# A change to a kernel

A Trainium2 kernel in raw Bass. Each change is traced through the code before it is run; then its result is given, and at the end why.

## The inputs

From the reference program:

~~~python
D_MODEL = 1024
BATCH = 1
SEQ = 256
DEPTH = 2
N_MIXERS = 4
RMS_EPS = 1e-6
LN_EPS = 1e-5
MLA_HEADS = 16
MLA_Q_RANK = 384
MLA_KV_RANK = 256
MLA_NOPE = 64
MLA_ROPE = 32
MLA_V = 64
ROPE_BASE = 10000.0
Q_BLOCK = 128
LRU_WIDTH = D_MODEL
LRU_HEADS = 8
LRU_HEAD_DIM = LRU_WIDTH // LRU_HEADS
CONV_WIDTH = 4
LRU_C = 8.0
POOL_WINDOWS = (2, 4, 8, 16)
POOL_GROUP = D_MODEL // len(POOL_WINDOWS)
GMLP_WIDTH = D_MODEL
GMLP_GROUPS = 4
GMLP_GROUP_DIM = GMLP_WIDTH // GMLP_GROUPS
GMLP_CHUNK = 128
D_FF = 3584
N_EXPERTS = 8
TOP_K = 2
MOE_BLOCK = 256
kernel_name = "hybrid_interleaved_mla_rglru_pool_gmlp_moe"
~~~

The reference program's inputs, by name, type and shape:

~~~text
x: float32 [1, 256, 1024]
positions: int32 [1, 256]
norm_mix: float32 [2, 1024]
norm_ffn: float32 [2, 1024]
norm_final: float32 [1024]
mla_w_in: float32 [1, 1024, 672]
mla_q_norm: float32 [1, 384]
mla_kv_norm: float32 [1, 256]
mla_w_uq: float32 [1, 384, 1536]
mla_w_ukv: float32 [1, 256, 2048]
mla_w_o: float32 [1, 1024, 1024]
lru_w_in: float32 [1, 1024, 2048]
lru_conv_w: float32 [1, 4, 1024]
lru_conv_b: float32 [1, 1024]
lru_w_a: float32 [1, 8, 128, 128]
lru_b_a: float32 [1, 1024]
lru_w_x: float32 [1, 8, 128, 128]
lru_b_x: float32 [1, 1024]
lru_lam: float32 [1, 1024]
lru_w_out: float32 [1, 1024, 1024]
pool_w_grp: float32 [0, 4, 256, 256]
pool_scale: float32 [0, 1024]
gmlp_w_in: float32 [0, 1024, 2048]
gmlp_ln_g: float32 [0, 1024]
gmlp_ln_b: float32 [0, 1024]
gmlp_w_s: float32 [0, 4, 128, 128]
gmlp_b_s: float32 [0, 4, 128]
gmlp_w_out: float32 [0, 1024, 1024]
ffn_w_gate: float32 [1, 1024, 3584]
ffn_w_up: float32 [1, 1024, 3584]
ffn_w_down: float32 [1, 3584, 1024]
moe_w_router: float32 [1, 1024, 8]
moe_w_gate: float32 [1, 8, 1024, 3584]
moe_w_up: float32 [1, 8, 1024, 3584]
moe_w_down: float32 [1, 8, 3584, 1024]
~~~

## The kernel

This version passes the check below. Parts that the changes do not touch are left out, as marked.

~~~python
from contextlib import ExitStack
import numpy as np
import concourse.bass as bass
from concourse import mybir
F32 = mybir.dt.float32
F32R = mybir.dt.float32r
BF16 = mybir.dt.bfloat16
I32 = mybir.dt.int32
ALU = mybir.AluOpType
ACT = mybir.ActivationFunctionType
AX = mybir.AxisListType.X
P = 128
BANK = 512
# ... lines 14 to 16 left out
def trunk(nc, x, positions, norm_mix, norm_ffn, norm_final, mla_w_in, mla_q_norm, mla_kv_norm,
# ... lines 18 to 20 left out
    T, D = x.shape[1], x.shape[2]
    TT, KT = T // P, D // P
# ... lines 23 to 35 left out
    SLOTS = 6
    RING = 16
    UNIT = 2048
    CONV = lru_conv_w.shape[1]
    assert T == 256 and D == 1024 and F % BANK == 0 and LAT == 672
    with ExitStack() as ctx:
# ... lines 42 to 60 left out
        psum = ctx.enter_context(nc.psum_tensor("psum", [P, 8, BANK], F32))
        with ExitStack() as s:
            early = sb(s, "early", [P, 3, UNIT], F32)
        with ExitStack() as split:
            w_hi = sb(split, "w_hi", [P, SLOTS, UNIT], F32R)
            w_lo = sb(split, "w_lo", [P, SLOTS, UNIT], F32R)
            with ExitStack() as s:
                gain_mla = sb(s, "gain_mla", [P, D], F32)
                xn_mla = sb(s, "xn_mla", [P, TT, D], F32)
                xTh_mla = sb(s, "xTh_mla", [P, KT, T], F32R)
                xTl_mla = sb(s, "xTl_mla", [P, KT, T], F32R)
# ... lines 72 to 74 left out
            with ExitStack() as s:
                gain_ffn = sb(s, "gain_ffn", [P, D], F32)
                xn_ffn = sb(s, "xn_ffn", [P, TT, D], F32)
                xTh_ffn = sb(s, "xTh_ffn", [P, KT, T], F32R)
                xTl_ffn = sb(s, "xTl_ffn", [P, KT, T], F32R)
# ... lines 80 to 82 left out
            with ExitStack() as s:
                gain_lru = sb(s, "gain_lru", [P, 2 * D], F32)
                xn_lru = sb(s, "xn_lru", [P, TT, D], F32)
                xTh_lru = sb(s, "xTh_lru", [P, KT, T], F32R)
                xTl_lru = sb(s, "xTl_lru", [P, KT, T], F32R)
                with ExitStack() as s2:
                    y_split = sb(s2, "y_split", [P, 2, KT // 2, T], F32R)
                gate_br = sb(s, "gate_br", [P, KT, T], F32)
                x_br = sb(s, "x_br", [P, KT, CONV - 1 + T], F32)
                with ExitStack() as s2:
                    a_sq = sb(s2, "a_sq", [P, KT // 2, T], F32)
                with ExitStack() as s2:
                    y_mid = sb(s2, "y_mid", [P, 2, KT // 4, T], F32R)
                xch = sb(s, "xch", [P, 2, T], F32R)
                xcl = sb(s, "xcl", [P, 2, T], F32R)
                sp_t = sb(s, "sp_t", [P, 8, KT], F32)
        with ExitStack() as s:
            raw_more = sb(s, "raw_more", [P, 2 * SLOTS, UNIT], F32)
            xn_moe = sb(s, "xn_moe", [P, TT, D], F32)
            with ExitStack() as s2:
                xT_moe = sb(s2, "xT_moe", [P, KT, T], F32)
# ... lines 104 to 111 left out
            onehot_T = sb(s, "onehot_T", [SLOT_TOKENS, T], F32)
            before = sb(s, "before", [P, P], F32)
# ... lines 114 to 140 left out
        xT_in = early[:, 2].rearrange("p (k t) -> p k t", t=T)
# ... lines 142 to 163 left out
        decay = gain_lru.rearrange("p (c t) -> p c t", t=T)
        drive = x_br[:, :, CONV - 1:]
        CB, BA, LAM, MOE_GAIN = 32, 40, 56, 64
        states = xn_lru.rearrange("p a (c t) -> p (a c) t", t=T)
        OUT_SPLIT = [(w_hi[:, 2], w_lo[:, 2]), (xTl_lru.rearrange("p k t -> p (k t)"), w_lo[:, 1])]
# ... lines 169 to 171 left out
        used = [sem(f"used{n}") for n in range(SLOTS)]
# ... lines 173 to 178 left out
        def lru_use(n):
            return n % SLOTS, LRU_BASE + n // SLOTS + 1
# ... lines 181 to 200 left out
        xT_hi = sem("xT_hi")
        xT_lo = sem("xT_lo")
# ... lines 203 to 244 left out
        xbr_ps = sem("xbr_ps")
        xbr_copied = sem("xbr_copied")
        gate_ps = sem("gate_ps")
        gate_copied = sem("gate_copied")
# ... lines 249 to 266 left out
        res_ready = sem("res_ready")
# ... lines 268 to 313 left out
        L_X, L_AX, L_G, L_OUT = 0, 4, 5, 9
# ... lines 315 to 325 left out
        def unit(t, s, b):
            return t[:, s, 0:UNIT // b * b].rearrange("p (a b) -> p a b", b=b)
        def load(sp, use, src):
            s, n = use
            if isinstance(n, int) and n == 2 and s < W_UQ:
                sp.wait_ge(used[s], 1)
# ... lines 332 to 336 left out
        def split_hi(act, use, width=UNIT):
            s, n = use
            act.wait_ge(landed[s], n * 16)
            if not isinstance(n, int) or n > 1:
                act.wait_ge(used[s], n - 1)
            act.activation(w_hi[:, s, 0:width], raw[:, s, 0:width], ACT.Copy).then_inc(hi_done[s], 1)
        def split_lo(eng, use, width=UNIT):
            s, n = use
            eng.wait_ge(hi_done[s], n)
            eng.tensor_tensor(w_lo[:, s, 0:width], raw[:, s, 0:width], w_hi[:, s, 0:width].bitcast(F32),
                              ALU.subtract).then_inc(lo_done[s], 1)
        LRU_HALVES = 2 * TT
        LRU_NORMED = 2 + 4
        XT_LRU = 8
        XT_MOE = XT_LRU + LRU_NORMED
# ... lines 352 to 354 left out
        def product(pe, out_ap, terms, start=True, stop=True, marks=(), units=()):
            marks, units = dict(marks), dict(units)
            for n, (sh, sl, mh, ml) in enumerate(terms):
                if n in units:
                    ready(pe, units[n])
                first, last = start and n == 0, stop and n == len(terms) - 1
                lone = dict(skip_group_check=True) if not (start and stop) else {}
                pe.matmul(out_ap, sh, mh, start=first, stop=False, **lone)
                pe.matmul(out_ap, sh, ml, start=False, stop=False, **lone)
                mm = pe.matmul(out_ap, sl, mh, start=False, stop=last, **lone)
                if n in marks:
                    mm.then_inc(marks[n], 1)
        def transpose_tokens(pe, phase, src, tiles=range(2)):
            for t in tiles:
                if phase < 2:
                    pe.wait_ge(xn_ready, TT * (phase - 1) + t + 1)
                for h in range(2):
                    if phase == 2:
                        pe.wait_ge(xn_ready, TT + 2 * t + h + 1)
                    for a in range(4):
                        kt = 4 * h + a
                        mm = pe.transpose(psum[:, 2 * t + h, a * P:(a + 1) * P],
                                          src[:, t, kt * P:(kt + 1) * P], ident[:])
                    mm.then_inc(xT_ps, 1)
        def xT_high(act, phase, dst, tiles=range(2), halves=range(2)):
            for t in tiles:
                for h in halves:
                    act.wait_ge(xT_ps, 4 * phase + 2 * t + h + 1)
                    act.activation(dst[:, 4 * h:4 * h + 4, t * P:(t + 1) * P],
                                   psum[:, 2 * t + h].rearrange("p (a b) -> p a b", b=P),
                                   ACT.Copy).then_inc(xT_hi, 1)
        def xT_low(dve, phase, dst, high, tiles=range(2), halves=range(2)):
            for t in tiles:
                for h in halves:
                    dve.wait_ge(xT_hi, 4 * phase + 2 * t + h + 1)
                    area = (slice(None), slice(4 * h, 4 * h + 4), slice(t * P, (t + 1) * P))
                    dve.tensor_tensor(dst[area], psum[:, 2 * t + h].rearrange("p (a b) -> p a b", b=P),
                                      high[area].bitcast(F32), ALU.subtract).then_inc(xT_lo, 1)
# ... lines 393 to 423 left out
            LAST_USE[None, j, 1] = (at + 17, 1)
        LOADS = sorted((ROUNDS * e + FIRST_USE[u], e, u[0] is None, u[1:], u[0] or 0)
                       for e in range(E) for u in FIRST_USE)
        LOADS = [(e, (None if is_down else m,) + rest) for at, e, is_down, rest, m in LOADS]
        PLACE = {load_: n for n, load_ in enumerate(LOADS)}
        LAPS = len(LOADS) // RING
        assert len(LOADS) == LAPS * RING
        LEAVES = sorted((at % ROUNDS, order, at // ROUNDS, u) for u, (at, order) in LAST_USE.items())
        LEFT = {u: (n + 1, later) for n, (at, order, later, u) in enumerate(LEAVES)}
        UNITS = len(LEAVES)
        FIRST_LEFT = {}
        missing = 0
        for at, order, later, u in LEAVES:
            if later:
                missing += 1
            else:
                FIRST_LEFT[u], missing = 1 + missing, 0
        assert missing == 0
        def leaves(u):
            n, later = LEFT[u]
            return UNITS * later + n
        def ring(n):
            s, part = RING_PLACES[n]
            return raw[:, s] if part == 0 else raw_more[:, s + (part - 1) * SLOTS]
        def before_ring(n):
            s, part = RING_PLACES[n]
            return MOE_BASE[s] if part == 0 else 0
        def weights(e, u, width):
            return ring(PLACE[e, u] % RING).rearrange("p (a b) -> p a b", b=width)
        def gate_up_done(eng, n, m, w):
            eng.wait_ge(freed, n * UNITS + leaves((m, w, 2 * WIDTH[m] - 1)))
        QUARTER_BANK = (2, 3, 5, 6)
        X_TOK_BANK = (7, 4)
        x_tok = a_sq[:, 0:TT]
        BANK_LOGIT, BANK_TOTAL, BANK_RANK, BANK_IDLE = (4, 6), 1, 0, 7
        FIRST_UP = (4, 5, 1)
        BANK_G, BANK_U, BANK_Y, BANK_T = (0, 1), (4, 5), (2, 3), (4, 5)
        MAIN_BANKS = [6, 7, 2, 3, 0, 1]
        LAST_BANKS = [(4, 5), (6, 7)]
        QUARTERS = [slice(32 * n, 32 * (n + 1)) for n in range(4)]
        SLOT_ROWS = slice(0, SLOT_TOKENS)
        ITEMS = [(b, d) for d in range(2) for b in range(BLOCKS)]
        H_BUF = [0, 1, 2, 3, 0, 1, 2]
        FULL = float(SLOT_TOKENS)
        block = ctx.enter_context(nc.Block())
        @block.sync
        def _(sp):
            sp.dma_start(res[:, 0, 0:2 * P], x[0, 0:P, 0:2 * P]).then_inc(x_first, 16)
            for n, (a, count) in enumerate(IN_PIECES):
                sp.dma_start(unit(raw, a // 3, LAT)[:, a % 3:a % 3 + count],
                             row_tiles(mla_w_in[0], a, count)).then_inc(w_in_landed[n], 16)
                if n == 0:
                    sp.dma_start(res[:, 0, 2 * P:D], x[0, 0:P, 2 * P:D]).then_inc(x_in[0], 16)
                if n == len(IN_PIECES) - 2:
                    sp.dma_start(res[:, 1], x[0, P:T]).then_inc(x_in[1], 16)
            for n in range(W_UQ, len(mla_units)):
                load(sp, mla_use(n), mla_units[n])
            for s in range(SLOTS - 1):
                load(sp, (s, FFN_BASE + 1), ffn_v[s // 2][0, s % 2, 0])
            sp.wait_ge(heads_over, 1)
            sp.dma_start(res[:], x[0].rearrange("(t p) d -> p t d", p=P)).then_inc(mix_gain_then_x, 16)
            load(sp, (SLOTS - 1, FFN_BASE + 1), ffn_v[2][0, 1, 0])
            with sp.Fori(1, STEPS) as i:
                for s in range(SLOTS):
                    load(sp, (s, i + FFN_BASE + 1), ffn_v[s // 2][0, s % 2, i])
            for n in range(len(lru_units)):
                s, c = lru_use(n)
# ... lines 491 to 499 left out
            def pass_loads(p):
                for i, (e, u) in enumerate(LOADS):
# ... lines 502 to 511 left out
                    elif part == 0 and s in (lru_use(L_OUT + 2)[0], lru_use(L_OUT + 3)[0]):
                        sp.wait_ge(lo_done[s], MOE_BASE[s])
                    elif part > 0 or MOE_BASE[s] > SPLIT_USES[s]:
                        sp.wait_ge(used[s], MOE_BASE[s] if part == 0 else SPLIT_USES[s])
# ... lines 516 to 533 left out
            for t in range(TT):
                for d in range(2):
                    cols = slice(d * BANK, (d + 1) * BANK)
# ... lines 537 to 540 left out
        def _(pool):
# ... lines 542 to 606 left out
            with pool.Fori(0, STEPS) as i:
                split_lo(pool, (SLOTS - 1, i + FFN_BASE + 1))
# ... lines 609 to 666 left out
        def _(act):
            def copy(dst, src):
                return act.activation(dst, src, ACT.Copy)
# ... lines 670 to 676 left out
            def xT_scaled(t):
                act.wait_ge(cols_ready, 1)
                act.wait_ge(xT_ps, 2 * t + 2)
                for a in range(4, KT):
                    ins = act.activation(xT_in[:, a, t * P:(t + 1) * P], psum[:, 2 * t + 1, (a - 4) * P:(a - 3) * P],
                                         ACT.Copy, scale=gain_col[:, a:a + 1])
                    if a % 2 == 1:
                        ins.then_inc(xT_hi, 1)
            def latents(t):
                act.wait_ge(rstd_ready, t + 1)
                for b in range(2):
                    if t == TT - 1 and b == 1:
                        act.wait_ge(used[mla_use(W_UQ - 1)[0]], 1)
                    else:
                        act.wait_ge(lat_ps, 2 * t + b + 1)
                    act.activation(latent[:, t, b * LAT // 2:(b + 1) * LAT // 2], psum[:, 4 + 2 * t + b, 0:LAT // 2],
                                   ACT.Copy, scale=x_rstd[:, t:t + 1]).then_inc(lat_ready, 1)
# ... lines 694 to 698 left out
            def q_copy(t):
                for b in range(3):
                    if t == TT - 1 and b == 2:
                        act.wait_ge(used[mla_use(W_UKV - 1)[0]], mla_use(W_UKV - 1)[1])
# ... lines 703 to 752 left out
            def o_high(g):
                act.wait_ge(o_ps, g + 1)
                copy(xTh_mla[:, g, :], psum[:, 6 + g % 2, 0:T]).then_inc(o_hi, 1)
# ... lines 756 to 775 left out
            def ffn_step(i, last=False):
# ... lines 777 to 780 left out
                act.wait_ge(used[1], i + FFN_BASE + 1)
# ... lines 782 to 794 left out
            def square_lru(t, b):
                act.wait_ge(res_ready, TT * t + b + 1)
                cols = slice(b * BANK, (b + 1) * BANK)
                act.activation(xn_lru[:, t, cols], res[:, t, cols], ACT.Square, scale=float(D) ** -0.5,
                               accum_out=sumsq[:, b * TT + t:b * TT + t + 1]).then_inc(squared, 1)
            s_ax = lru_use(L_AX)
# ... lines 801 to 803 left out
            xT_high(act, 2, xTh_lru, [0], [0])
            square_lru(1, 1)
            xT_high(act, 2, xTh_lru, [0], [1])
            for g in range(4):
                act.wait_ge(xT_ps, XT_LRU + 2 + g + 1)
                copy(xTh_lru[:, 2 * g:2 * g + 2, P:T], psum[:, QUARTER_BANK[g], 0:2 * P].rearrange("p (a b) -> p a b", b=P)
                     ).then_inc(xT_hi, 1)
            act.wait_ge(wx_landed, 16)
            split_hi(act, s_ax)
            act.wait_ge(xbr_ps, 1)
            copy(x_tok[:, 0], psum[:, X_TOK_BANK[0], 0:2 * P]).then_inc(xbr_copied, 1)
            s_x, n_x = lru_use(L_X)
            act.wait_ge(used[s_x], n_x)
            copy(x_tok[:, 1], psum[:, X_TOK_BANK[1], 0:2 * P]).then_inc(xbr_copied, 1)
            def x_copy(c):
                s, n = lru_use(L_X + c // 2)
                if c < 2:
                    act.wait_ge(xbr_ps, 2)
                elif c % 2 == 0:
                    act.wait_ge(xbr_ps, c // 2 + 2)
                else:
                    act.wait_ge(used[s], n)
                copy(x_br[:, c, CONV - 1:], psum[:, QUARTER_BANK[c] if c < 2 else c % 2, 0:T]).then_inc(xbr_copied, 1)
# ... lines 827 to 829 left out
                act.activation(states[:, c], x_br[:, c, 0:T], ACT.Identity, scale=par[:, c:c + 1],
# ... lines 831 to 836 left out
            def sigmoids(c):
                if c < KT - 1:
                    act.wait_ge(ri_ps, c + 1)
                else:
                    act.wait_ge(used[s_ax[0]], s_ax[1])
                for g, dst in enumerate([decay[:, c], drive[:, c]]):
                    act.activation(dst, psum[:, 2 + c % 2, g * T:(g + 1) * T], ACT.Sigmoid,
# ... lines 844 to 851 left out
            def gate_out(c, func):
                s, n = lru_use(L_G + c // 2)
                if c % 2 == 0:
                    act.wait_ge(gate_ps, c // 2 + 1)
                else:
                    act.wait_ge(used[s], n)
                act.activation(gate_br[:, c, :], psum[:, 4 + c % 4, 0:T], func).then_inc(gate_copied, 1)
            def roots(h):
                act.wait_ge(mult_in, h + 1)
                act.activation(states[:, 4 * h:4 * h + 4], states[:, 4 * h:4 * h + 4],
                               ACT.Sqrt).then_inc(mult_ready, 1)
            SPLITS = {2: L_G, 3: L_G + 1, 5: L_G + 2, 7: L_G + 3}
            for i in range(KT):
                x_copy(i)
                if 0 <= i - 2:
                    xc_high(i - 2)
                if 0 <= i - 4:
                    sigmoids(i - 4)
                if i in SPLITS:
                    split_hi(act, lru_use(SPLITS[i]))
            xc_high(KT - 2)
            sigmoids(4)
            xc_high(KT - 1)
            sigmoids(5)
            tanhs(0)
            gate_out(0, ACT.Copy)
            sigmoids(6)
            sigmoids(7)
            gate_out(1, ACT.Copy)
# ... lines 881 to 888 stand in the diff
            act.activation(gate_br[:, 0:4], gate_br[:, 0:4], ACT.Gelu_apprx_tanh).then_inc(gelu_ready, 1)
            gate_out(4, ACT.Gelu_apprx_tanh)
            gate_out(5, ACT.Gelu_apprx_tanh)
            s, c = lru_use(L_OUT + 1)
            act.wait_ge(landed[s], c * 16)
            act.wait_ge(used[1], SPLIT_USES[1])
            copy(w_hi[:, 1], raw[:, s]).then_inc(hi_done[s], 1)
            gate_out(6, ACT.Gelu_apprx_tanh)
            act.wait_ge(y_ready, 1)
            copy(y_mid[:, 0], states[:, 2:4]).then_inc(y_hi, 1)
            gate_out(7, ACT.Gelu_apprx_tanh)
            for n, place in ((0, 2), (1, 1)):
                s, c = lru_use(L_OUT + 2 + n)
                act.wait_ge(landed[s], c * 16)
                act.wait_ge(used[place], SPLIT_USES[place])
                copy(OUT_SPLIT[n][0], raw[:, s]).then_inc(hi_done[s], 1)
            act.wait_ge(y_ready, 2)
            copy(y_split[:, 0], states[:, 4:KT]).then_inc(y_hi, 1)
            def square(t, b, scratch):
                cols = slice(b * BANK, (b + 1) * BANK)
                act.activation(scratch[:, t, cols], res[:, t, cols], ACT.Square, scale=float(D) ** -0.5,
                               accum_out=half_sq[:, b * TT + t:b * TT + t + 1]).then_inc(squared, 1)
            def xT_copy(t):
                act.wait_ge(xT_ps, XT_MOE + 2 * t + 1)
                copy(xT_moe[:, 0:4, t * P:(t + 1) * P],
                     psum[:, 2 * t].rearrange("p (a b) -> p a b", b=P)).then_inc(xT_moe_a, 1)
            for b in range(2):
                act.wait_ge(res_ready, LRU_HALVES + b + 1)
                square(0, b, xn_moe)
# ... lines 918 to 923 left out
            for b in range(2):
                act.wait_ge(gained, b + 1)
                cols = slice(b * BANK, (b + 1) * BANK)
                act.activation(xn_moe[:, 1, cols], xn_moe[:, 1, cols], ACT.Copy,
# ... lines 928 to 943 left out
            def expert(n, p, first=False):
                for m in range(4):
                    if m == 1 and not first:
                        main_copies(n - 1, p, range(6))
                    if m > 0 or not first:
                        act.wait_ge(hT_ready, n * STEPS + FIRST_BANK[m])
                    tanh(n, m)
                    if m == 1 and first:
                        act.wait_ge(exp_in, p + 2)
                        act.activation(rs[:, 3], rs[:, 2], ACT.Exp).then_inc(exp_out, 1)
            with act.Fori(0, n_pass) as p:
                expert(p * E, p, first=True)
# ... lines 956 to 962 left out
        def _(pe):
# ... lines 964 to 968 left out
            def keep_busy(n, bank):
                for _ in range(n):
                    pe.matmul(psum[:, bank, 3 * P:4 * P], zeros[:], zeros[:], start=True, stop=True)
            def latent_products(t, a):
# ... lines 973 to 977 left out
                if a % 2 == 0:
                    pe.wait_ge(xT_lo if a < 4 else xT_hi, 2 * t + a % 4 // 2 + 1)
                for b in range(2):
                    for rows_q in QUARTERS:
                        c0 = t * P + rows_q.start
                        mm = pe.matmul(psum[rows_q, 4 + 2 * t + b, 0:LAT // 2], xT_in[:, a, c0:c0 + 32],
                                       unit(raw, s, LAT)[:, a % 3, b * LAT // 2:(b + 1) * LAT // 2],
                                       start=a == 0, stop=a == KT - 1, tile_position=(0, rows_q.start),
                                       skip_group_check=True)
                    if a == KT - 1 and (t, b) != (TT - 1, 1):
                        mm.then_inc(lat_ps, 1)
                if t == TT - 1 and a in (2, 5, KT - 1):
                    mm.then_inc(used[s], 1)
# ... lines 991 to 1000 left out
            keep_busy(18, 6)
# ... lines 1002 to 1004 left out
            keep_busy(5, 6)
            pe.wait_ge(x_first, 16)
            transpose_input(0, range(2))
            keep_busy(6, 6)
# ... lines 1009 to 1015 left out
            pe.wait_ge(xT_hi, 2)
# ... lines 1017 to 1029 left out
            def up_projection(first, tiles, k0, banks, done, t, b):
                pe.wait_ge(c_lo_s, 2 * (t + 1))
                terms, marks, units = [], {}, {}
                last = t == TT - 1 and b == len(banks[t]) - 1
                for a in range(tiles):
                    s = mla_use(first + a)[0]
                    if t == 0 and b == 0:
                        units[a] = mla_use(first + a)
                    tok = slice(t * P, (t + 1) * P)
                    cols = slice(b * BANK, (b + 1) * BANK)
                    terms.append((c_hi[:, k0 + a, tok], c_lo[:, k0 + a, tok], w_hi[:, s, cols], w_lo[:, s, cols]))
                    if last:
                        marks[a] = used[s]
                if not last:
                    marks[tiles - 1] = done
                for sm, n in BANK_FREE.get((first, t, b), ()):
                    pe.wait_ge(sm, n)
                product(pe, psum[:, banks[t][b]], terms, marks=marks, units=units)
# ... lines 1048 to 1091 left out
            def values(g):
# ... lines 1093 to 1097 left out
                quarters = [(2 * g + n // 2, n % 2, slice(32 * n, 32 * (n + 1))) for n in range(4)]
                for h, half_v, rows_o in quarters:
                    c0 = h * V + half_v * 32
                    pe.matmul(psum[rows_o, 6 + g % 2, 0:T], v[:, 0, c0:c0 + 32], probs_T[:, h % 4, 0:T],
                              start=True, stop=False, tile_position=(0, rows_o.start))
                for h, half_v, rows_o in quarters:
                    c0 = h * V + half_v * 32
                    mm = pe.matmul(psum[rows_o, 6 + g % 2, P:T], v[:, 1, c0:c0 + 32], probs_T[:, h % 4, T:3 * P],
                                   start=False, stop=True, tile_position=(0, rows_o.start))
                mm.then_inc(o_ps, 1)
            def out_projection(t, b, tiles=range(KT)):
                terms, marks, units = [], {}, {}
# ... lines 1110 to 1112 left out
                for n, a in enumerate(tiles):
# ... lines 1114 to 1120 left out
                    tok, cols = slice(t * P, (t + 1) * P), slice(b * BANK, (b + 1) * BANK)
                    terms.append((xTh_mla[:, a, tok], xTl_mla[:, a, tok], unit(w_hi, s, D)[:, a % 2, cols],
                                  unit(w_lo, s, D)[:, a % 2, cols]))
                    if last and a % 2 == 1:
                        marks[n] = used[s]
                    elif not last and a == KT - 1:
                        marks[n] = proj_ps
                product(pe, psum[:, 2 * t + b], terms, start=tiles[0] == 0, stop=tiles[-1] == KT - 1, marks=marks,
# ... lines 1129 to 1153 left out
            pe.wait_ge(xT_lo, 6)
            for b in range(4):
                pe.matmul(psum[:, 4 + b, 0:P], zeros[:], zeros[:], start=True, stop=False, skip_group_check=True)
            def ffn_step(i, first=False, last=False):
                def half_layer(w, t, bank, marks):
                    units = {4 * h: (2 * w + h, i + FFN_BASE + 1) for h in range(2)} if t == 0 else {}
                    tok = slice(t * P, (t + 1) * P)
                    product(pe, psum[:, bank], [
                        (xTh_ffn[:, a, tok], xTl_ffn[:, a, tok], unit(w_hi, 2 * w + a // 4, BANK)[:, a % 4],
                         unit(w_lo, 2 * w + a // 4, BANK)[:, a % 4]) for a in range(KT)], marks=marks, units=units)
                def transpose_second():
                    pe.wait_ge(f_hid, i * TT + TT)
                    for a in range(4):
                        mm = pe.transpose(psum[:, 2, a * P:(a + 1) * P], hid_f[:, 1, a * P:(a + 1) * P], ident[:])
                    mm.then_inc(fT_ps, 1)
                def down(t, b, marks):
                    units = {2 * h: (4 + h, i + FFN_BASE + 1) for h in range(2)} if t == 0 and b == 0 else {}
                    product(pe, psum[:, 4 + 2 * t + b], [
                        (hTh_f[:, t, a], hTl_f[:, t, a],
                         unit(w_hi, 4 + a // 2, D)[:, a % 2, b * BANK:(b + 1) * BANK],
                         unit(w_lo, 4 + a // 2, D)[:, a % 2, b * BANK:(b + 1) * BANK]) for a in range(4)],
                        start=False, stop=False, marks=marks, units=units)
                half_layer(0, 0, 0, {KT - 1: fg_ps})
                if first:
                    transpose_tokens(pe, 1, xn_ffn, [1])
                half_layer(1, 0, 1, {KT - 1: fu_ps})
                if first:
                    pe.wait_ge(xT_lo, 8)
                half_layer(0, 1, 2, {3: used[0], 7: used[1]})
                half_layer(1, 1, 3, {3: used[2], 7: used[3]})
                pe.wait_ge(fT_lo, i * TT + 1)
                over = {3: fd_ps} if last else {}
                down(0, 0, over)
                transpose_second()
                down(0, 1, over)
                pe.wait_ge(fT_lo, i * TT + 2)
                down(1, 0, over)
                down(1, 1, {1: used[4], 3: used[5]})
            ffn_step(0, first=True)
            with pe.Fori(1, STEPS - 1) as i:
# ... lines 1194 to 1207 stand in the diff
                    mm = pe.transpose(psum[:, QUARTER_BANK[c], t * P:(t + 1) * P], x_tok[:, t, c * P:(c + 1) * P], ident[:])
                if t == 1:
                    mm.then_inc(xbr_ps, 1)
            def transpose_quarter(g):
                pe.wait_ge(xn_ready, TT + 2 + g + 1)
                for a in range(2):
                    kt = 2 * g + a
# ... lines 1215 to 1237 stand in the diff
                if c % 2 == 0:
                    ready(pe, (s, n))
# ... lines 1240 to 1246 stand in the diff
                            for a in range(2 * g, 2 * g + 2)], start=g == 0, stop=g == 3,
                            marks={1: done if c % 2 == 0 else used[s]} if g == 3 else {})
            def gates_of(c):
                s, n = lru_use(L_AX)
                if c == 0:
                    ready(pe, (s, n))
                if c >= 2:
                    pe.wait_ge(ri_ready, 2 * c - 2)
                pe.wait_ge(xc_lo, c + 1)
                for g in range(2):
                    wg_hi = unit(w_hi, s, P)[:, g * KT + c]
                    wg_lo = unit(w_lo, s, P)[:, g * KT + c]
                    product(pe, psum[:, 2 + c % 2, g * T:(g + 1) * T],
                            [(wg_hi, wg_lo, xch[:, c % 2], xcl[:, c % 2])],
                            marks={} if g == 0 else {0: ri_ps if c < KT - 1 else used[s]})
            for i in range(2, 2 * KT):
                if i < KT:
                    if i >= 4:
                        pe.wait_ge(xbr_copied, TT + i - 1)
                    channels(L_X, i, i % 2, xbr_ps)
                else:
                    c = i - KT
                    if c >= 4:
                        pe.wait_ge(gate_copied, c - 3)
                    channels(L_G, c, 4 + c % 4, gate_ps)
                if 3 <= i < KT + 2:
                    gates_of(i - 3)
                if i == KT + 1:
                    gates_of(KT - 1)
# ... lines 1276 to 1291 left out
            def count(t):
# ... lines 1293 to 1295 left out
                def counted(bank, t_of, stationary, first, last):
                    return pe.matmul(psum[:, bank, t_of * E:(t_of + 1) * E], stationary, sel, start=first, stop=last,
                                     skip_group_check=True)
# ... lines 1299 to 1304 left out
            for t in range(TT):
                for b in range(2):
                    for a in range(2):
                        s, n = lru_use(L_OUT)
                        if t == 0 and b == 0 and a == 0:
                            pe.wait_ge(landed[s], n * 16)
                        for rows_q in QUARTERS:
                            c0 = t * P + rows_q.start
                            mm = pe.matmul(psum[rows_q, 2 * t + b], states[:, a, c0:c0 + 32],
                                           unit(raw, s, D)[:, a % 2, b * BANK:(b + 1) * BANK], start=a == 0,
                                           stop=False, tile_position=(0, rows_q.start), skip_group_check=True)
                        if (t, b) == (TT - 1, 1) and a == 1:
                            mm.then_inc(used[s], 1)
            pe.wait_ge(y_lo, 1)
            for t in range(TT):
                for b in range(2):
                    s, n = lru_use(L_OUT + 1)
                    tok, cols = slice(t * P, (t + 1) * P), slice(b * BANK, (b + 1) * BANK)
                    hi, lo = (w.rearrange("p (a b) -> p a b", b=D) for w in (w_hi[:, 1], raw_lo[:, s]))
                    product(pe, psum[:, 2 * t + b],
                            [(y_mid[:, 0, a, tok], y_mid[:, 1, a, tok], hi[:, a, cols], lo[:, a, cols])
                             for a in range(2)], start=False, stop=False,
                            marks={1: used[s]} if (t, b) == (TT - 1, 1) else {},
                            units={0: (s, n)} if (t, b) == (0, 0) else {})
            pe.wait_ge(y_lo, 2)
            for t in range(TT):
                for b in range(2):
                    for n in range(2):
# ... lines 1333 to 1335 left out
                        tok, cols = slice(t * P, (t + 1) * P), slice(b * BANK, (b + 1) * BANK)
                        hi, lo = (w.rearrange("p (a b) -> p a b", b=D) for w in OUT_SPLIT[n])
                        product(pe, psum[:, 2 * t + b],
                                [(y_split[:, 0, 2 * n + a, tok], y_split[:, 1, 2 * n + a, tok], hi[:, a, cols],
                                  lo[:, a, cols]) for a in range(2)], start=False, stop=n == 1,
                                marks={1: out_ps} if n == 1 else {},
                                units={0: lru_use(L_OUT + 2 + n)} if (t, b) == (0, 0) else {})
                    if (t, b) == (1, 0):
                        logits(0)
            def tile(rows_q, bank, cols, stationary, moving, start, stop):
                return pe.matmul(psum[rows_q, bank, cols], stationary, moving, start=start, stop=stop,
                                 tile_position=(0, rows_q.start), skip_group_check=True)
            def gather_rows(a, t):
                cols = slice((a % 4) * SLOT_TOKENS, (a % 4 + 1) * SLOT_TOKENS)
                return pe.matmul(psum[:, BANK_T[a // 4], cols], xn_moe[:, t, a * P:(a + 1) * P], onehot[:, t],
                                 start=t == 0 and a % 4 == 0, stop=t == TT - 1, skip_group_check=True)
# ... lines 1352 to 1368 left out
            keep_busy(10, BANK_IDLE)
            count(1)
            keep_busy(12, BANK_IDLE)
# ... lines 1372 to 1378 left out
            def combine_last(t, d):
                for rows_q in QUARTERS:
                    c0 = t * P + rows_q.start
                    mm = tile(rows_q, LAST_BANKS[d][t], slice(0, BANK), onehot_T[:, c0:c0 + 32],
# ... lines 1383 to 1386 left out
            def down_main(e, j, a, i, start=False, stop=False):
                b, d = ITEMS[i]
                return tile(QUARTERS[3], MAIN_BANKS[i], slice(0, BANK), hT[:, H_BUF[j], a, QUARTERS[b]],
                            down_weights(e, j, a, d), start=start, stop=stop)
            def down_side(e, j, a, d, start=False, stop=False):
                for b in range(BLOCKS):
                    mm = tile(QUARTERS[b], BANK_Y[d], slice(0, BANK), hT[:, H_BUF[j], a, QUARTERS[b]],
# ... lines 1394 to 1436 left out
            def first_step(p):
                n = p * E
                pe.wait_ge(m_mid, n * 4 + 1)
                for phase in range(3):
                    for a in range(KT):
# ... lines 1442 to 1451 left out
                        for b in range(BLOCKS):
                            mm = tile(QUARTERS[b], bank, slice(0, BANK), xg[:, a, QUARTERS[b]], moving,
# ... lines 1454 to 1456 left out
                        mm = tile(QUARTERS[3], FIRST_UP[phase], slice(0, BANK), xg[:, a, QUARTERS[phase]],
# ... lines 1458 to 1460 left out
            def expert(p, e):
# ... lines 1462 to 1467 left out
                for m in range(1 if e == 0 else 0, 4):
                    for w in range(2):
# ... lines 1470 to 1474 left out
                        for a in range(KT):
# ... lines 1476 to 1478 left out
                            for h in range(WIDTH[m]):
                                for b in range(BLOCKS):
                                    mm = tile(QUARTERS[b], (BANK_G, BANK_U)[w][h], slice(0, BANK),
# ... lines 1482 to 1523 left out
        def _(dve):
# ... lines 1525 to 1531 left out
            def inverse_rms(n, src, scratch, width, at=0):
# ... lines 1533 to 1535 left out
                s = slice(at, at + n)
# ... lines 1537 to 1568 left out
            def xT_scaled(t, firsts=(0, 2)):
                for a in firsts:
                    dve.wait_ge(xT_ps, 2 * t + (a // 2 if t == 0 else 0) + 1)
                    dve.tensor_tensor(xT_in[:, a:a + 2, t * P:(t + 1) * P],
                                      psum[:, 2 * t, a * P:(a + 2) * P].rearrange("p (a b) -> p a b", b=P),
                                      gain_col[:, a:a + 2].unsqueeze(2).broadcast_to([P, 2, P]),
                                      ALU.mult).then_inc(xT_lo, 1)
# ... lines 1576 to 1604 left out
            def latent_norm(t):
                dve.wait_ge(lat_ready, 2 * (t + 1))
                for n, (c0, c1) in enumerate(parts):
                    col = slice(2 * t + n, 2 * t + n + 1)
# ... lines 1609 to 1622 left out
            def c_low(t):
                for b, n in enumerate([4, 1]):
                    dve.wait_ge(c_hi_s, 2 * t + b + 1)
                    area = (slice(None), slice(4 * b, 4 * b + n), slice(t * P, (t + 1) * P))
# ... lines 1627 to 1629 left out
            split_lo(dve, mla_use(W_UQ), UQ)
            split_lo(dve, mla_use(W_UQ + 1), UQ)
            c_low(0)
            split_lo(dve, mla_use(W_UQ + 2), UQ)
            latent_norm(1)
            c_low(1)
            for n in range(W_UKV, W_O):
                split_lo(dve, mla_use(n), UKV)
# ... lines 1638 to 1652 left out
            split_lo(dve, mla_use(W_O))
            rope_queries(1)
            for n in (W_O + 1, W_O + 2):
                split_lo(dve, mla_use(n))
            def kv_copy(n):
                t, b = KV_ORDER[n]
                if n == len(KV_ORDER) - 1:
                    dve.wait_ge(used[mla_use(W_O - 1)[0]], mla_use(W_O - 1)[1])
# ... lines 1661 to 1684 left out
            def o_low(g):
                dve.wait_ge(o_hi, g + 1)
                dve.tensor_tensor(xTl_mla[:, g, :], psum[:, 6 + g % 2, 0:T], xTh_mla[:, g, :].bitcast(F32),
                                  ALU.subtract).then_inc(o_lo, 1)
            def last_low(b):
                s, n = mla_use(W_O + 3)
                dve.wait_ge(hi_done[s], n)
                half_of = [unit(w, s, D)[:, :, b * BANK:(b + 1) * BANK] for w in (w_lo, raw, w_hi)]
# ... lines 1693 to 1711 left out
            def add_projection(t, done, last_use, banks=range(2)):
                for b in banks:
                    if t == TT - 1 and b == 1:
                        dve.wait_ge(used[last_use[0]], last_use[1])
# ... lines 1716 to 1719 left out
            for s in (0, 1):
                split_lo(dve, (s, FFN_BASE + 1))
# ... lines 1722 to 1744 left out
            split_lo(dve, (2, FFN_BASE + 1))
            add_projection(1, proj_ps, mla_use(W_O + 3), [1])
            norm(1, xn_ffn, gain_ffn, gain_in)
            split_lo(dve, (3, FFN_BASE + 1))
# ... lines 1749 to 1753 left out
            def f_times_up(i, t):
# ... lines 1755 to 1757 left out
                else:
                    dve.wait_ge(used[3], i + FFN_BASE + 1)
# ... lines 1760 to 1772 left out
            def ffn_step(i, first=False):
                for s in (4,) if first else (2, 3, 4):
                    split_lo(dve, (s, i + FFN_BASE + 1))
# ... lines 1776 to 1780 left out
                split_lo(dve, (0, i + FFN_BASE + 2))
                f_times_up(i, 1)
                split_lo(dve, (1, i + FFN_BASE + 2))
                f_hT_low(i, 1)
            ffn_step(0, first=True)
            with dve.Fori(1, STEPS) as i:
                ffn_step(i)
            def add_ffn(t, b):
                if (t, b) == (1, 1):
                    dve.wait_ge(used[5], FFN_BASE + STEPS)
# ... lines 1791 to 1800 left out
            def normed_lru(t):
                dve.wait_ge(gain_in, 16 * 2)
                dve.wait_ge(rstd_ready, var_count[0])
                for b in range(2):
                    cols = slice(b * BANK, (b + 1) * BANK)
# ... lines 1806 to 1813 left out
            xT_low(dve, 2, xTl_lru, xTh_lru, [0], [0])
            variance_lru(1)
            xT_low(dve, 2, xTl_lru, xTh_lru, [0], [1])
            dve.wait_ge(rstd_ready, var_count[0])
            for g in range(4):
                cols = slice(2 * g * P, 2 * (g + 1) * P)
                dve.scalar_tensor_tensor(out=xn_lru[:, 1, cols], in0=res[:, 1, cols], scalar=rstd[:, 1:2],
                                         in1=gain_lru[:, cols], op0=ALU.mult, op1=ALU.mult).then_inc(xn_ready, 1)
            for g in range(4):
                dve.wait_ge(xT_hi, XT_LRU + 2 + g + 1)
                area = (slice(None), slice(2 * g, 2 * g + 2), slice(P, T))
                dve.tensor_tensor(xTl_lru[area], psum[:, QUARTER_BANK[g], 0:2 * P].rearrange("p (a b) -> p a b", b=P),
                                  xTh_lru[area].bitcast(F32), ALU.subtract).then_inc(xT_lo, 1)
            def conv(c):
                dve.wait_ge(tap_ready, c + 1)
                for w in range(1, CONV):
                    ins = dve.scalar_tensor_tensor(out=states[:, c], in0=x_br[:, c, w:w + T],
# ... lines 1831 to 1834 left out
                ins.then_inc(xc_ready, 1)
            def xc_low(c):
                dve.wait_ge(xc_hi, c + 1)
                dve.tensor_tensor(xcl[:, c % 2], states[:, c], xch[:, c % 2].bitcast(F32),
                                  ALU.subtract).then_inc(xc_lo, 1)
            def driven(c):
                dve.wait_ge(ri_ready, 2 * c + 2)
                dve.tensor_tensor(drive[:, c], drive[:, c], states[:, c], ALU.mult).then_inc(drive_ready, 1)
            def multiplier(h):
                s4 = slice(4 * h, 4 * h + 4)
                dve.wait_ge(a_ready, 8 * h + 8)
                if h > 0:
                    dve.wait_ge(mult_in, h)
                link(dve.tensor_tensor(a_sq[:], decay[:, s4], decay[:, s4], ALU.mult))
                dve.scalar_tensor_tensor(out=states[:, s4], in0=a_sq[:], scalar=1.0, in1=states[:, s4],
                                         op0=ALU.add, op1=ALU.mult).then_inc(mult_in, 1)
            def recurrence(h):
                s4 = slice(4 * h, 4 * h + 4)
                dve.wait_ge(mult_ready, h + 1)
                link(dve.tensor_tensor(drive[:, s4], drive[:, s4], states[:, s4], ALU.mult))
                for c in range(4 * h, 4 * h + 4):
                    dve.tensor_tensor_scan(states[:, c], decay[:, c], drive[:, c], 0.0, ALU.mult,
                                           ALU.add).then_inc(state_ready, 1)
            def gated(h):
                s4 = slice(4 * h, 4 * h + 4)
                dve.wait_ge(state_ready, 4 * h + 4)
                if h == 0:
                    dve.wait_ge(gelu_ready, 1)
                else:
                    dve.wait_ge(gate_copied, KT)
# ... lines 1865 to 1871 stand in the diff
                    xc_low(i - 1)
                if 0 <= i - 4:
                    driven(i - 4)
# ... lines 1875 to 1886 stand in the diff
            recurrence(1)
            dve.wait_ge(y_hi, 1)
            dve.tensor_tensor(y_mid[:, 1], states[:, 2:4], y_mid[:, 0].bitcast(F32), ALU.subtract).then_inc(y_lo, 1)
            s, c = lru_use(L_OUT + 1)
            dve.wait_ge(hi_done[s], c)
            dve.tensor_tensor(raw_lo[:, s], raw[:, s], w_hi[:, 1].bitcast(F32), ALU.subtract).then_inc(lo_done[s], 1)
            gated(1)
            def out_low(n):
                s, c = lru_use(L_OUT + 2 + n)
                dve.wait_ge(hi_done[s], c)
                dve.tensor_tensor(OUT_SPLIT[n][1], raw[:, s], OUT_SPLIT[n][0].bitcast(F32),
                                  ALU.subtract).then_inc(lo_done[s], 1)
            out_low(0)
            dve.wait_ge(y_hi, 2)
            dve.tensor_tensor(y_split[:, 1], states[:, 4:KT], y_split[:, 0].bitcast(F32),
                              ALU.subtract).then_inc(y_lo, 1)
            out_low(1)
            dve.wait_ge(moe_in, 48)
            dve.tensor_tensor(wr_gain[:], wr[:], par[:, MOE_GAIN:MOE_GAIN + KT].unsqueeze(2).broadcast_to([P, KT, E]),
                              ALU.mult).then_inc(wr_ready, 1)
            def residual(t, halves=(0, 1)):
                for b in halves:
                    dve.wait_ge(out_ps, 2 * t + b + 1)
                    r = res[:, t, b * BANK:(b + 1) * BANK]
                    dve.tensor_tensor(r, r, psum[:, 2 * t + b], ALU.add).then_inc(res_ready, 1)
                    dve.wait_ge(res_ready, LRU_HALVES + TT * t + b + 1)
            def xT_copy(t):
                dve.wait_ge(xT_ps, XT_MOE + 2 * t + 2)
                dve.tensor_copy(xT_moe[:, 4:8, t * P:(t + 1) * P],
                                psum[:, 2 * t + 1].rearrange("p (a b) -> p a b", b=P)).then_inc(xT_moe_v, 1)
# ... lines 1917 to 1933 left out
            def with_gain(b):
                cols = slice(b * BANK, (b + 1) * BANK)
# ... lines 1936 to 1987 left out
            def times_up(n, m, h, first=False):
                dve.wait_ge(m_mid, n * 4 + (m + 2))
                gate_up_done(dve, n, m, 1)
                cols = slice(h * BANK, (h + 1) * BANK)
                if first and m == 0 and h == 0:
# ... lines 1993 to 2059 left out
            def half_sum(d):
                cols = slice(d * BANK, (d + 1) * BANK)
# ... lines 2062 to 2078 left out
            def expert(p, e, e_next, to_xg, first=False, last=False):
                n = p * E + e
                for m in range(4):
                    if m == 1 and not first:
                        dve.wait_ge(y_stored, p * 16 * (E - 1) + e * 16 + 48)
                        sums(n - 1)
                    if m == 1 and first:
                        choice_difference(p)
                        find_rows(p)
                    if m == 2 and first:
# ... lines 2089 to 2094 left out
                    for h in range(WIDTH[m]):
                        times_up(n, m, h, first)
# ... lines 2097 to 2100 left out
            with dve.Fori(0, pass_count) as p:
# ... lines 2102 to 2104 left out
                expert(p, 0, 1, xg_odd, first=True)
# ... lines 2106 to 2125 left out
            for t in range(TT):
                var_count[0] += 1
                dve.wait_ge(rstd_ready, var_count[0])
                for d in range(2):
                    cols = slice(d * BANK, (d + 1) * BANK)
# ... lines 2131 to 2151 left out
~~~

## The check

Each version is built for the chip and then run in the instruction-level simulator with its race detector on. The run must end, and the outputs must be finite and agree with the reference within bounds. A version can fail by a data race, a semaphore race, a deadlock, NaN or inf, wrong values, a read of memory that it has not written, or a refusal by the build. The simulator fills memory that was never written with NaN and refuses most reads of bytes that still belong to an earlier tile.

## Change 1, to the kernel above

~~~diff
--- before.py
+++ after.py
@@ -881,8 +881,6 @@
             decays(0)
             tanhs(1)
             decays(1)
-            gate_out(2, ACT.Copy)
-            gate_out(3, ACT.Copy)
             for h in range(2):
                 roots(h)
             act.wait_ge(gate_copied, 4)
@@ -1194,14 +1192,18 @@
                 ffn_step(i)
             ffn_step(STEPS - 1, last=True)
             transpose_tokens(pe, 2, xn_lru, [0])
-            keep_busy(14, X_TOK_BANK[1])
-            def x_tokens(t, kt):
+            keep_busy(6, X_TOK_BANK[1])
+            def x_tokens_high(t, kt):
                 s, n = lru_use(L_X)
-                tok = slice(t * P, (t + 1) * P)
-                product(pe, psum[:, X_TOK_BANK[t], 0:2 * P],
-                        [(xTh_lru[:, kt, tok], xTl_lru[:, kt, tok], unit(w_hi, s, 256)[:, kt], unit(w_lo, s, 256)[:, kt])],
-                        start=kt == 0, stop=kt == KT - 1,
-                        marks={0: (xbr_ps, used[s])[t]} if kt == KT - 1 else {})
+                out, x_hi = psum[:, X_TOK_BANK[t], 0:2 * P], xTh_lru[:, kt, t * P:(t + 1) * P]
+                pe.matmul(out, x_hi, unit(w_hi, s, 256)[:, kt], start=kt == 0, stop=False, skip_group_check=True)
+                pe.matmul(out, x_hi, unit(w_lo, s, 256)[:, kt], start=False, stop=False, skip_group_check=True)
+            def x_tokens_low(t, kt):
+                s, n = lru_use(L_X)
+                mm = pe.matmul(psum[:, X_TOK_BANK[t], 0:2 * P], xTl_lru[:, kt, t * P:(t + 1) * P],
+                               unit(w_hi, s, 256)[:, kt], start=False, stop=kt == KT - 1, skip_group_check=True)
+                if kt == KT - 1:
+                    mm.then_inc((xbr_ps, used[s])[t], 1)
             def x_turn(t):
                 pe.wait_ge(xbr_copied, t + 1)
                 for c in range(2):
@@ -1215,23 +1217,32 @@
                     mm = pe.transpose(psum[:, QUARTER_BANK[g], a * P:(a + 1) * P], xn_lru[:, 1, kt * P:(kt + 1) * P], ident[:])
                 mm.then_inc(xT_ps, 1)
             ready(pe, lru_use(L_X))
+            pe.wait_ge(xT_hi, XT_LRU + 1)
+            for kt in range(4):
+                x_tokens_high(0, kt)
             pe.wait_ge(xT_lo, XT_LRU + 1)
             for kt in range(4):
-                x_tokens(0, kt)
+                x_tokens_low(0, kt)
+            pe.wait_ge(xT_hi, XT_LRU + 2)
+            x_tokens_high(0, 4)
+            x_tokens_high(0, 5)
             transpose_quarter(0)
+            x_tokens_high(0, 6)
+            transpose_quarter(1)
+            x_tokens_high(0, 7)
+            transpose_quarter(2)
             pe.wait_ge(xT_lo, XT_LRU + 2)
-            x_tokens(0, 4)
-            transpose_quarter(1)
-            transpose_quarter(2)
-            x_tokens(0, 5)
+            x_tokens_low(0, 4)
+            x_tokens_low(0, 5)
             transpose_quarter(3)
-            x_tokens(0, 6)
-            x_tokens(0, 7)
-            for kt in range(KT):
-                if kt % 2 == 0:
-                    pe.wait_ge(xT_lo, XT_LRU + 2 + kt // 2 + 1)
-                x_tokens(1, kt)
-                if kt == 5:
+            x_tokens_low(0, 6)
+            x_tokens_low(0, 7)
+            for g in range(4):
+                pe.wait_ge(xT_lo, XT_LRU + 2 + g + 1)
+                for kt in range(2 * g, 2 * g + 2):
+                    x_tokens_high(1, kt)
+                    x_tokens_low(1, kt)
+                if g == 2:
                     x_turn(0)
             def channels(first, c, bank, done):
                 s, n = lru_use(first + c // 2)
@@ -1240,7 +1251,7 @@
                 cols = slice((c % 2) * P, (c % 2 + 1) * P)
                 for h in range(2):
                     for g in range(2 * h, 2 * h + 2):
-                        if (first, c, g) == (L_X, 2, 2):
+                        if (first, c, g) == (L_X, 2, 1):
                             x_turn(1)
                         product(pe, psum[:, bank, 0:T], [
                             (unit(w_hi, s, 256)[:, a, cols], unit(w_lo, s, 256)[:, a, cols], xTh_lru[:, a], xTl_lru[:, a])
@@ -1865,7 +1876,7 @@
                 dve.tensor_tensor(states[:, s4], states[:, s4], gate_br[:, s4], ALU.mult).then_inc(y_ready, 1)
             for n in (L_X + 2, L_AX):
                 split_lo(dve, lru_use(n))
-            SPLITS = {1: L_X + 3, 4: L_G, 6: L_G + 1}
+            SPLITS = {1: L_X + 3, 4: L_G}
             for i in range(KT):
                 conv(i)
                 if 0 <= i - 1:
@@ -1875,12 +1886,23 @@
                 if i in SPLITS:
                     split_lo(dve, lru_use(SPLITS[i]))
             xc_low(KT - 1)
+            split_lo(dve, lru_use(L_G + 1))
             driven(4)
             split_lo(dve, lru_use(L_G + 2))
             for c in range(5, KT):
                 driven(c)
+            def gate_kept(c):
+                s, n = lru_use(L_G + c // 2)
+                if c % 2 == 0:
+                    dve.wait_ge(gate_ps, c // 2 + 1)
+                else:
+                    dve.wait_ge(used[s], n)
+                dve.wait_ge(gate_copied, c)
+                dve.tensor_copy(gate_br[:, c, :], psum[:, 4 + c % 4, 0:T]).then_inc(gate_copied, 1)
             split_lo(dve, lru_use(L_G + 3))
+            gate_kept(2)
             multiplier(0)
+            gate_kept(3)
             multiplier(1)
             recurrence(0)
             gated(0)
~~~

### Trace

1. The hunks, in order.
 - ACT: `gate_out(2, ACT.Copy)` and `gate_out(3, ACT.Copy)` go (banks 6 and 7, `gate_copied`, `gate_br[:, 2:4]`).
 - PE: `keep_busy` on bank 4 shrinks from 14 to 6. `x_tokens` becomes `x_tokens_high` and `x_tokens_low` (banks 7 and 4, `xbr_ps`, `used[0]`).
 - PE schedule: high products for tile 0 now follow `xT_hi`. Quarter transposes (banks 2, 3, 5, 6) interleave.
 - PE: `x_turn(1)` moves from g=2 to g=1 of channel 2.
 - DVE: `L_G + 1` leaves `SPLITS` and is split after `xc_low(KT - 1)`.
 - DVE: new `gate_kept(2)` and `gate_kept(3)` sit around `multiplier(0)`.

2. Do two engines raising `gate_copied` confuse a wait? ACT raises it to 1 and 2 in `gate_out(0)` and `gate_out(1)`. `gate_kept(2)` has `dve.wait_ge(gate_copied, c)` with c=2 and raises it to 3; `gate_kept(3)` waits for 3 and raises it to 4. ACT has `act.wait_ge(gate_copied, 4)` before the Gelu and `gate_out(4)`, so 5 to 8 come from ACT alone. Each value has one possible source.

3. Do the PE reuses of those banks still wait correctly? For c=6, bank 4+2=6, PE waits `gate_copied` ≥ c-3 = 3, the increment of the copy reading bank 6. For c=7, bank 7, it waits 4, the copy reading bank 7. Reads wait `gate_ps` ≥ 2 for c=2, and `used[0]` ≥ LRU_BASE+2 for c=3 (unit 6: slot 0). A VectorE fp32 read of PSUM into SBUF is legal. Gelu reads `gate_br[:, 0:4]` after value 4. Closed.

4. Can the moved copies deadlock? `gate_kept(2)` needs ACT past `gate_out(1)`, which follows `sigmoids(7)`. That needs PE `gates_of(7)` at i=9, and so `xc_lo` 8 and `ri_ready` 12; DVE gives the former in `xc_low(7)`, before the new code. PE i=10 needs `lo_done[0]` for `L_G + 1`, now issued right after `xc_low(7)`. PE i=10 and i=11 need no `gate_copied`. `roots(0)` needs `multiplier(0)`, behind `gate_kept(2)` alone; `multiplier(1)` is behind `gate_kept(3)`, which needs channel 3 of the gate. No cycle in the printed lines.

5. Arithmetic of the split products: for each kt the terms are high·high, high·low, low·high, the same three as `product`. For t=0, kt=0 high carries `start=True`; all later ones are False. Order in bank 7 is high 0..3, low 0..3, high 4..7, then low 4..7, with stop and `xbr_ps` on low 7. Nothing in between starts in bank 7: the transposes use banks 2, 3 and 5 before low 4 and bank 6 before low 6. The bits stay set, so sums are complete. For t=1 in bank 4, `keep_busy` is earlier in the queue and the first high starts anew.

6. Operands: high 0..3 need `xTh_lru[:, 0:4, 0:P]`, written by ACT's increment to 9; the wait is `XT_LRU + 1` = 9. High 4..7 wait for 10. Low products wait for `xT_lo` 9 and 10. For t=1, `xT_lo` 11..14 follow their own `xT_hi`. All bytes are written before use.

7. Can `transpose_quarter(0)` run too early, ahead of `xT_lo` 10? It waits `xn_ready` ≥ TT+3 = 5. On DVE that increment follows both `xT_low` halves of tile 0. The quarter banks had ffn banks 5 and 6 among them; the first `square_lru(1, 1)`-dependent variance also precedes this increment. ACT can supply `xT_hi` 10 without it. No cycle.

8. `x_turn(1)` earlier: it needs `xbr_copied` 2, which needs `used[0]` from low(1,7), earlier in the PE queue. Its transposes go to banks 2 and 3, while channel 2 accumulates in bank 0. Harmless.

9. Who last read bank 7 before `x_tokens_high(0, 0)` overwrites it? In the ffn, `down(t, b)` uses `psum[:, 4 + 2 * t + b]`, so (1,1) is bank 7. DVE's `add_ffn(1, 1)` reads it after `dve.wait_ge(used[5], FFN_BASE + STEPS)`. Before the change, the first PE write in bank 7 waited `xT_lo` 9 from DVE. The VectorE queue is in order, and `variance_lru(1)`, needing squares of tile 1, comes just after that `xT_low`.

10. What does the new write wait for? `ready(pe, lru_use(L_X))` concerns slot 0; the last dve `ffn_step` already splits slots 0 and 1 of use i+FFN_BASE+2, ahead of `add_ffn`. `xT_hi` 9 comes from ACT's `xT_high(act, 2, xTh_lru, [0], [0])`. ACT's `square_lru(1, 1)`, which waits `res_ready` ≥ 4 (the end of `add_ffn(1, 1)`), stands after that instruction. So ACT brings no proof that bank 7 was read. The transposes behind `xT_hi` 9 and 10 wait `xn_ready` 3 and 4, tile 0 only, needing `add_ffn(0, 0)` and `(0, 1)`.

11. Does DVE's own order close it? Only if `add_ffn(1, 1)` stands before `normed_lru(0)`; those calls are in left-out lines 1806 to 1813. The printed lines give no such dependence: tile 0 sums end at `fd_ps`, while PE still runs `down(1, ·)`, so tile 0 can be normalised first. ACT's order (tile 0 high half, then square of (1,1)) fits `add_ffn(1, 1)` coming after `normed_lru(0)`. In that case PE writes bank 7 with nothing ordering it after the DVE read. The Trainium skill's page on PSUM says TensorE and VectorE on one bank and quadrant at once collide, and nothing arbitrates.

12. Weighing: the gate copies, counters and sums hold. The exposed place is bank 7, whose ordering after the `add_ffn(1, 1)` read rested on `xT_lo` 9 and is now `xT_hi` 9. The unseen DVE call order could still close it, but every printed edge points to it being open. The forecast is a data race between the first `x_tokens_high(0, 0)` and the residual add reading bank 7.

Verdict before the run: it fails with a data race (chance of passing: 35 in 100).

### Result

The version failed with a data race.

~~~text
PsumBankConflict: PSUM bank conflict (core 0): PE WRITE(psum) and the earlier DVE READ(psum) both use PSUM bank 7, partitions 0-31, and nothing orders them: the earlier instruction is DVE instruction #436 and engine PE is only synchronized with DVE instructions through #435.
Prior Instruction I-10879 : DVE TensorTensor wait:S[used5]>=9 out=[dt.float32@res_set+1536:[[2048, 128], [1, 512]]] in=[dt.float32@res_set+1536:[[2048, 128], [1, 512]], dt.float32@psum_set+3584:[[4096, 128], [1, 512]]] op=AluOpType.add  update:S[res_ready]++1
Current Instruction I-4462 :  PE Matmult wait:S[xT_hi]>=9 out=[dt.float32@psum_set+3584:[[4096, 128], [1, 256]]] in=[dt.float32r@w_hi_set:[[12288, 128], [1, 256]], dt.float32r@xTh_lru_set:[[2048, 128], [1, 128]]] start_tensor_calc=True stop_tensor_calc=False tile_size=(128, 128) tile_position=(0, 0) 
~~~

## Trying a fix

Steps 9 to 12 found this fault. DVE #436 is `add_ffn(1, 1)` reading bank 7 and raising `res_ready`; the PE write is `x_tokens_high(0, 0)`, whose `xT_hi` wait for 9 covers DVE only through #435. A direct wait for `res_ready` 4 must precede it.

~~~diff
--- before.py
+++ after.py
@@ -1218,4 +1218,5 @@
                 mm.then_inc(xT_ps, 1)
             ready(pe, lru_use(L_X))
+            pe.wait_ge(res_ready, LRU_HALVES)
             pe.wait_ge(xT_hi, XT_LRU + 1)
             for kt in range(4):
~~~

`LRU_HALVES` is 4, the count after all four ffn additions, so the bank 7 read ends first. DVE needs only `used[5]` from earlier PE work, so no cycle arises; the additions after 4 wait for later `out_ps`. Quarter banks are covered by `xn_ready` 5. The remaining risk is a hidden fault in the shared `gate_copied` counts or in left-out lines, which the traced order makes unlikely. Chance of passing: 88 in 100.

The patched version passed the check.

The run confirms that the wait on `res_ready` cures the conflict and hides no second one in the simulator; the patched version was not run on a chip. It orders the whole of `x_tokens_high(0, ...)` after the residual add, giving up only the overlap with that add; the split products remain. "DVE needs only `used[5]`" is too narrow: the last block's `over = {3: fd_ps}` marks serve the earlier additions, likely through left-out lines. That the four additions bring `res_ready` to 4 also rests in part on left-out lines; the message shows one increment by the bank 7 addition, and the waits in `square_lru` and `residual` fit that count.

## Why change 1 failed

Before the change, the first write to bank 7 waited for `xT_lo` 9, raised by DVE itself in `xT_low(dve, 2, xTl_lru, xTh_lru, [0], [0])`, later in its in-order queue than the residual add. The call `add_ffn(1, 1)` itself is in left-out lines; its place before that `xT_low` is inferred from the version before the change, which passed.

The deciding rule stands on the Trainium skill's PSUM page: two engines may not use one bank and quadrant unordered. By that page an overlap raises PSUM_COLLISION and can spoil the read, so the result on a chip can be wrong; whether the two meet in time was not run.

The trace in hindsight. Steps 9 to 11 decided it and hold. Step 11 rested on left-out DVE lines and inferred their order from ACT's; the message bears the open edge out, and step 12 forecast it. The patched version keeps the `gate_kept` copies, the split products and the earlier `x_turn(1)`, so closing those in steps 2 to 8 agrees with the run.

To carry over. When a matmul's wait moves from one engine's semaphore to another's, ask what else the old wait proved: trace the last read or write by another engine in the destination PSUM bank and the quadrants written, and see whether the new chain still reaches that access.
